# A change to a kernel

A Trainium2 kernel in Tile for eight cores. Each change is traced through the code before it is run; then its result is given, and at the end why.

## The inputs

From the reference program:

~~~python
D_MODEL = 1024
BATCH = 1
SEQ = 1024
DEPTH = 1
CHUNK = 64
N_META = 16
SWA_HEADS = 8
SWA_KV_HEADS = 2
SWA_HEAD_DIM = 64
SWA_WINDOW = 128
SWA_WIN_CHUNKS = SWA_WINDOW // CHUNK
MLA_HEADS = 4
MLA_NOPE = 128
MLA_ROPE = 64
MLA_V = 128
MLA_Q_LORA = 256
MLA_KV_LORA = 128
MLA_Q_BLOCK = 128
ROPE_BASE = 10000.0
REL_BUCKETS = 32
REL_MAX_DIST = 128
D_FF = 2816
EPS = 1e-6
NEG_INF = -1e30
SWA_Q_W = SWA_HEADS * SWA_HEAD_DIM
SWA_KV_W = SWA_KV_HEADS * SWA_HEAD_DIM
D_IN = SWA_Q_W + 2 * SWA_KV_W + MLA_Q_LORA + MLA_KV_LORA + MLA_ROPE
D_MIX_OUT = SWA_Q_W + MLA_HEADS * MLA_V
kernel_name = "hymba_swa_sink_mla_macaron"
_drawn_inputs = setup_float32
def setup_float32(seed: int = 0) -> dict:
    key = jax.random.key(0)
    ks = jax.random.split(key, 22)
    def nrm(k, shape, scale):
        return jax.random.normal(k, shape, jnp.float32) * scale
    def gain(k, shape):
        return 1.0 + 0.1 * jax.random.normal(k, shape, jnp.float32)
    return {
        "x": nrm(ks[0], (BATCH, SEQ, D_MODEL), 1.0),
        "meta_tokens": nrm(ks[1], (N_META, D_MODEL), 1.0),
        "g_ffn1": gain(ks[2], (DEPTH, D_MODEL)),
        "w1_gate": nrm(ks[3], (DEPTH, D_MODEL, D_FF), D_MODEL ** -0.5),
        "w1_up": nrm(ks[4], (DEPTH, D_MODEL, D_FF), D_MODEL ** -0.5),
        "w1_down": nrm(ks[5], (DEPTH, D_FF, D_MODEL), D_FF ** -0.5),
        "g_mix": gain(ks[6], (DEPTH, D_MODEL)),
        "w_in": nrm(ks[7], (DEPTH, D_MODEL, D_IN), D_MODEL ** -0.5),
        "sinks": nrm(ks[8], (DEPTH, SWA_HEADS), 1.0),
        "rel_bias": nrm(ks[9], (REL_BUCKETS, SWA_HEADS), 0.5),
        "g_q_lora": gain(ks[10], (DEPTH, MLA_Q_LORA)),
        "w_uq": nrm(ks[11], (DEPTH, MLA_Q_LORA, MLA_HEADS, MLA_NOPE + MLA_ROPE), MLA_Q_LORA ** -0.5),
        "g_kv_lora": gain(ks[12], (DEPTH, MLA_KV_LORA)),
        "w_uk": nrm(ks[13], (DEPTH, MLA_KV_LORA, MLA_HEADS, MLA_NOPE), MLA_KV_LORA ** -0.5),
        "w_uv": nrm(ks[14], (DEPTH, MLA_KV_LORA, MLA_HEADS, MLA_V), MLA_KV_LORA ** -0.5),
        "w_o": nrm(ks[15], (DEPTH, D_MIX_OUT, D_MODEL), D_MIX_OUT ** -0.5),
        "g_ffn2": gain(ks[16], (DEPTH, D_MODEL)),
        "w2_gate": nrm(ks[17], (DEPTH, D_MODEL, D_FF), D_MODEL ** -0.5),
        "w2_up": nrm(ks[18], (DEPTH, D_MODEL, D_FF), D_MODEL ** -0.5),
        "w2_down": nrm(ks[19], (DEPTH, D_FF, D_MODEL), D_FF ** -0.5),
        "g_final": gain(ks[20], (D_MODEL,)),
    }
def setup_float32(seed=0):
    import zlib
    import numpy as np
    out = dict(_drawn_inputs(seed))
    spreads = {}
    factors = {'sinks': 41.743, 'g_q_lora': 6.547, 'g_kv_lora': 4.594, 'rel_bias': 4.46, 'g_ffn2': 4.307}
    for name, (base, spread) in spreads.items():
        noise = np.random.default_rng([zlib.crc32(name.encode()), seed]).standard_normal(out[name].shape)
        drawn = base * np.exp(spread * noise) if base else spread * noise
        out[name] = __import__('jax').numpy.asarray(drawn.astype(out[name].dtype))
    for name, factor in factors.items():
        out[name] = (out[name] * factor).astype(out[name].dtype)
    return out
def setup_inputs():
    return {k: jnp.asarray(v).astype(jnp.bfloat16) for k, v in setup_float32(0).items()}
~~~

## The kernel

This version passes the check below. Parts that the changes do not touch are left out, as marked.

~~~python
import math
import ml_dtypes
import numpy as np
import concourse.bass as bass
import concourse.tile as tile
from concourse import mybir
from concourse.libnrt import PhysicalAddress, get_dma_mask_from_physical, logical_to_physical_core_id
BF = mybir.dt.bfloat16
F32 = mybir.dt.float32
F16 = mybir.dt.float16
ALU = mybir.AluOpType
ACTF = mybir.ActivationFunctionType
# ... lines 13 to 17 left out
NK = 1040
NB = 208
UW = 464
BIG = 60000.0
def input_shard_spec():
    return {
        "x": (None, PAIR, None),
        "meta_tokens": (PAIR, None),
        "w1_gate": (None, None, "hbm"),
        "w1_up": (None, None, "hbm"),
        "w1_down": (None, "hbm", None),
        "w2_gate": (None, None, "hbm"),
        "w2_up": (None, None, "hbm"),
# ... lines 31 to 36 left out
def _tables():
    inv = (np.float32(10000.0) ** (-np.arange(0, 64, 2, dtype=np.float32) / np.float32(64))).astype(np.float32)
    cs = np.zeros((8, 128, 130), np.float32)
    onehot = np.zeros((8, 32, UW), np.float32)
    bmask = np.zeros((8, 128, NB), np.float32)
    kmask = np.zeros((8, 2, NK), np.float32)
    for c in range(8):
# ... lines 44 to 46 left out
        cs[c] = np.concatenate([cos, cos, -sin, sin], axis=0)
# ... lines 48 to 61 left out
    return cs, onehot, bmask, kmask
def kernel(tc: tile.TileContext, ins: dict, outs: list) -> None:
    nc = tc.nc
    out = outs[0]
    cs_np, oh_np, bm_np, km_np = _tables()
    d_cs = nc.inline_tensor(cs_np, name="t_cs")
    d_oh = nc.inline_tensor(oh_np.astype(NPBF), name="t_oh")
    d_bm = nc.inline_tensor(bm_np.astype(NPBF), name="t_bm")
    d_km = nc.inline_tensor(km_np.astype(np.float16), name="t_km")
    d_id = nc.inline_tensor(np.eye(128).astype(NPBF), name="t_id")
    d_rev = nc.inline_tensor(np.eye(128)[::-1].copy().astype(NPBF), name="t_rev")
    ind = np.zeros((2, 512), np.float32)
    ind[0] = (np.arange(512) % 128 < 64)
# ... lines 75 to 80 stand in the diff
    with (
        tc.sbuf_pool(name="sb", bufs=1) as sb,
        tc.sbuf_pool(name="wk", bufs=2) as wk,
    ):
        def T(name, shape, dt=BF, tag=None):
            return sb.tile(shape, dt, name=name, tag=tag or name)
        ld = nc.sync.dma_start
        x2, mt = ins["x"][0], ins["meta_tokens"]
        xA, xB = T("xA", [128, 1024]), T("xB", [128, 1024])
        ident = T("ident", [128, 128])
        xm = T("xm", [4, 1024])
        g1b = T("g1b", [128, 8])
        tc.keep_in_program_order(nc.scalar.preload_act_table_set("natural_log_exp_and_others"))
# ... lines 94 to 106 stand in the diff
            for i in chunks:
                j0, w = GCH[i]
                for src, nm in ((wgate, "g"), (wup, "u")):
                    t = sb.tile([128, 8, w * 128], BF, name=f"w{n}{nm}{i}", tag=f"w{nm}{i}")
                    pat = "(p k) f -> p k f" if n == 1 else "(k p) f -> p k f"
                    ds.append(ld(t[:], src[0].rearrange(pat, k=8)[:, :, j0 * 128 : (j0 + w) * 128]))
                    ts[nm, i] = t
            return ts, ds
        def load_d(n, wdown):
            d, ds = [], []
            for i, (j0, w) in enumerate(DCH):
                t = sb.tile([128, w, 1024], BF, name=f"w{n}d{i}", tag=f"wd{i}")
                ds.append(ld(t[:], wdown[0, j0 * 128 : (j0 + w) * 128, :].rearrange("(j p) d -> p j d", p=128)))
                d.append(t)
            return d, ds
        def gpick(ts, nm, j):
            for i, (j0, w) in enumerate(GCH):
                if j0 <= j < j0 + w:
                    return ts[nm, i][:, :, (j - j0) * 128 : (j - j0 + 1) * 128]
        def dpick(ts, j):
            for t, (j0, w) in zip(ts, DCH):
                if j0 <= j < j0 + w:
                    return t[:, j - j0, :]
        relb, oh, bm = T("relb", [32, 8]), T("oh", [32, UW]), T("bm", [128, NB])
        gpid = nc.gpsimd.partition_id()
        def per_core(eng, t, d, p):
            eng.dma_start(t, d[:, :, :][bass.ds(p, 1)].rearrange("o p f -> (o p) f"))
# ... lines 134 to 141 stand in the diff
        xmo = T("xmo", [2, 1024])
        ld(xmo[:], mt[bass.ds(half * 2, 2), :])
        w1d, _ = load_d(1, ins["w1_down"])
        cs = T("cs", [128, 130], F32)
        per_core(nc.sync, cs[:], d_cs, pid)
        krx = T("krx", [66, NK], F16)
        per_core(nc.sync, krx[64:66], d_km, pid)
        qx = T("qx", [66, 512], F16)
        ld(qx[64:66], d_ind[:, :])
        fold = T("fold", [128, 128], F16)
        ld(fold[:], d_fold[:, :])
        rev = T("rev", [128, 128])
        ld(rev[:], d_rev[:, :])
        gb = T("gb", [128, 19])
        with nc.allow_non_contiguous_dma("small gains"):
            ld(gb[:, 0:8], ins["g_mix"][0].rearrange("(m p) -> p m", p=128))
            ld(gb[:, 8:16], ins["g_ffn2"][0].rearrange("(m p) -> p m", p=128))
            ld(gb[:, 16:18], ins["g_q_lora"][0].rearrange("(m p) -> p m", p=128))
            ld(gb[:, 18:19], ins["g_kv_lora"][0].rearrange("(m p) -> p m", p=128))
        win = T("win", [128, 8, 1216])
# ... lines 162 to 184 stand in the diff
        n2r = n2[:, 1]
        r2 = T("r2", [128, 1024])
        GROUP = [list(range(8))]
        def pair_send(cc, dst, src, sem):
            for arm in tc.SwitchCoreId([mybir.EngineType.Pool], n=128):
                me = arm.pa.phys
                pa = PhysicalAddress.from_phys(me ^ 1)
                cc.remote_dma(
                    dst, src, remote_sem=sem, pid=pa.pnc, routing_id=pa.rid,
                    dma_engine_mask=get_dma_mask_from_physical(me, me ^ 1),
# ... lines 195 to 204 stand in the diff
                return pool.tile(shape, dt, name=name, tag=tag, **kw)
            def rstd(r, ss, n):
                nc.scalar.activation(r, ss, ACTF.Ln, bias=epst[0 : ss.shape[0]], scale=1.0 / n)
# ... lines 208 to 271 stand in the diff
                    nc.tensor.matmul(pd[:], dpick(w1d, j)[:, m * 128 : (m + 1) * 128], hT[:, j, 130:260], start=j == 0, stop=j == 10)
                if m % 2:
                    nc.scalar.activation(s1[:, m, :], pd[:], ACTF.Copy, scale=0.5)
# ... lines 275 to 280 stand in the diff
            xmT = T("xmT", [128, 8, 2], F32)
            nc.vector.tensor_copy(xmT[:], pt[:])
# ... lines 283 to 370 stand in the diff
            psA_cm.__exit__(None, None, None)
        psS_cm = tc.psum_pool(name="psS", bufs=4, reuse_waits="tile")
        psS = psS_cm.__enter__()
        def t_tile(name, shape, dt=F32):
            return bank(psS, name, shape, dt, tag="t")
        def sc_tile(name, shape=[128, 2, 512]):
            return bank(psS, name, shape, F32, tag="sc", bufs=2)
        qa = T("qa", [128, 8, 128])
        nc.gpsimd.memset(qa[:], 0.0)
        rs8 = T("rs8", [128, 128], F32)
        nc.gpsimd.tensor_scalar(rs8[:], rs1[:, 0:128], 0.125, None, ALU.mult)
        vx, cm = T("vx", [128, 128]), T("cm", [128, 128], F16)
# ... lines 383 to 386 left out
        cqg, cqs = T("cqg", [128, 2, 128], F16), T("cqs", [128, 2, 128])
        qn, qt, ql = T("qn", [128, 4, 128], F16), T("qt", [128, 4, 128], F16), T("ql", [128, 4, 128], F16)
        rq, csq2 = T("rq", [128, 128], F32), T("csq2", [128, 128], F32)
        ckvR = ckvT[:].rearrange("p (r f) -> p r f", r=8)
        krR = krx[:].rearrange("p (r f) -> p r f", r=8)
        scale = 192.0 ** -0.5
        mixq, mix = T("mixq", [128, 1024]), T("mix", [128, 8, 128], tag="xmo")
        mx8, nm8, sm8, es8, ri8 = (T(n, [128, 8], F32) for n in ("mx8", "nm8", "sm8", "es8", "ri8"))
        psw = [T("psw%d" % a, [128, 4, 256], tag=("s1", "xown")[a]) for a in range(2)]
        for a in range(2):
            nc.gpsimd.memset(psw[a][:, :, NB:256], 0.0)
        ckv = T("ckv", [128, 9, 128], F16)
        pTs = [T("pTs%d" % a, [128, 4, 2, 128], tag=("sq1", "wkr")[a]) for a in range(2)]
        nmx, nms, sm, ri, mm = (T(n, [128, 4], F32) for n in ("nmx", "nms", "sm", "ri", "mm"))
        msb = T("msb", [128, 4, 16], F32)
        pm, pTm, ols = {}, {}, {}
        def proj2(name, c0, parts):
            p = t_tile(name, [128, 128])
            for i, n in enumerate(parts):
                for k in range(8):
                    nc.tensor.matmul(p[:], win[:, k, c0 : c0 + 128], n[:, k, 0:128], start=i + k == 0, stop=k == 7 and i == len(parts) - 1)
# ... lines 408 to 414 stand in the diff
        def swa_q(t):
            p = proj2("pqa", t * 128, (n1T,))
            nc.vector.tensor_tensor(qa[0:64, t, :], p[0:64], rs8[0:64], ALU.mult)
            nc.vector.tensor_tensor(qa[64:128, t + 4, :], p[64:128], rs8[64:128], ALU.mult)
        def q_norm():
            pqs = t_tile("pqs", [128, 128])
            for t in range(2):
                nc.tensor.matmul(pqs[:], ones[:], cqs[:, t, :], start=t == 0, stop=t == 1)
            rstd(rq[:], pqs[:], 256)
            nc.gpsimd.tensor_tensor(csq2[:], cs[:, 0:128], rq[:], ALU.mult)
        def q_nope():
            pn = t_tile("pn", [128, 4, 128])
            for h in range(4):
                for t in range(2):
                    nc.tensor.matmul(pn[:, h, :], wuq[:, t, h, 0:128], cqg[:, t, :], start=t == 0, stop=t == 1)
            nc.scalar.copy(qn[:], pn[:])
        def q_rope():
# ... lines 432 to 435 left out
            nc.vector.tensor_tensor(qt[:], pr[:], csq2[:].unsqueeze(1).to_broadcast([128, 4, 128]), ALU.mult)
        def q_latent():
            pl = t_tile("pl", [128, 4, 128])
            for h in range(4):
                nc.tensor.matmul(pl[:, h, :], wukT[:, h, :], qn[:, h, :], start=True, stop=True)
            nc.vector.tensor_tensor(ql[:], pl[:], rq[:].unsqueeze(1).to_broadcast([128, 4, 128]), ALU.mult)
        def q_fold():
            pqf = t_tile("pqf", [128, 512])
            nc.tensor.matmul(pqf[:], fold[:], qt[:].rearrange("p h q -> p (h q)"), start=True, stop=True)
            nc.scalar.copy(qx[0:64], pqf[0:64])
        def gathered():
            prev = (vpid + 7) % 8
            pv = kvall[:, bass.ds(prev, 1), :]
            nc.vector.tensor_copy(kband[:, 128:192], pv[:, 0, 0:64])
            nc.vector.tensor_copy(kband[:, 192:208].rearrange("p (r f) -> p r f", f=2), kvall[:, :, 64:66])
            nc.vector.tensor_copy(vx[:, 0:64], pv[:, 0, 66:130])
            nc.vector.tensor_copy(vx[:, 64:80].rearrange("p (r f) -> p r f", f=2), kvall[:, :, 130:132])
            nc.vector.tensor_copy(cm[:, 0:16].rearrange("p (r f) -> p r f", f=2), ckvR[:, :, 128:130])
        swt = {}
        def swa_scores(a):
            sc = sc_tile("sw").rearrange("p a (b c) -> p (a b) c", b=2)
            swt[a] = sc
            for i in range(4):
                nc.tensor.matmul(sc[:, i, 0:NB], rev[:], bias[:, 4 * a + i, :], start=True, stop=False)
                nc.tensor.matmul(sc[:, i, 0:NB], qa[:, 4 * a + i, :], kband[:], start=False, stop=True)
        def swa_exp(a):
            sc, c = swt[a], slice(4 * a, 4 * a + 4)
            nc.vector.tensor_reduce(mx8[:, c], sc[:, :, 0:NB], AX.X, ALU.max)
            nc.vector.tensor_tensor(mx8[:, c], mx8[:, c], snk[:, c], ALU.max)
            nc.vector.tensor_scalar(nm8[:, c], mx8[:, c], -1.0, None, ALU.mult)
            nc.gpsimd.tensor_tensor(es8[:, c], snk[:, c], nm8[:, c], ALU.add)
            for i in range(4):
                h = 4 * a + i
                nc.scalar.activation(psw[a][:, i, 0:NB], sc[:, i, 0:NB], ACTF.Exp, bias=nm8[:, h : h + 1])
            nc.scalar.activation(es8[:, c], es8[:, c], ACTF.Exp)
        def swa_turn(a):
            pt = t_tile("pts", [128, 4, 2, 128], BF)
            for i in range(4):
                for b in range(2):
                    nc.tensor.transpose(pt[:, i, b, :], psw[a][:, i, b * 128 : (b + 1) * 128], ident[:])
            nc.scalar.copy(pTs[a][:], pt[:])
        def swa_values(a):
# ... lines 478 to 482 left out
            nc.vector.tensor_tensor(sm8[:, c], pos[:, :, 64], es8[:, c], ALU.add)
            nc.vector.reciprocal(ri8[:, c], sm8[:, c])
            nc.vector.tensor_tensor(mixq[:, a * 256 : (a + 1) * 256].rearrange("p (h d) -> p h d", h=4), pos[:, :, 0:64],
                                    ri8[:, c].unsqueeze(2).to_broadcast([128, 4, 64]), ALU.mult)
        def swa_mix():
            pt = t_tile("ptmx", [128, 4, 128], BF)
            for k in range(4):
                nc.tensor.transpose(pt[:, k, :], mixq[:, k * 128 : (k + 1) * 128], ident[:])
            nc.vector.tensor_copy(mix[:, 0:4, :], pt[:])
        def turn_v():
            pt = t_tile("ptv", [128, 2, 128], BF)
            nc.tensor.transpose(pt[:, 0, :], vband[:, 0:128], ident[:])
            nc.tensor.transpose(pt[:, 1, :], vx[:], ident[:])
            nc.scalar.copy(vT[:, :, :, 0:64], pt[:].rearrange("p b (a d) -> p b a d", a=2))
        def turn_ckv():
            pt = t_tile("ptc", [128, 8, 128], F16)
            for i in range(8):
                nc.tensor.transpose(pt[:, i, :], ckvR[:, i, 0:128], identh[:])
            nc.vector.tensor_copy(ckv[:, 0:8, :], pt[:])
            pt = t_tile("ptc9", [128, 128], F16)
            nc.tensor.transpose(pt[:], cm[:], identh[:])
            nc.vector.tensor_copy(ckv[:, 8, :], pt[:])
        def mla_meta():
            pt = t_tile("ptms", [128, 4, 16])
            for h in range(4):
                o = pt[:, h, :].rearrange("p (r f) -> p r f", f=2)
                nc.tensor.matmul(o, ql[:, h, :], ckvR[:, :, 128:130], start=True, stop=False)
                nc.tensor.matmul(o, qx[:, h * 128 : (h + 1) * 128], krR[:, :, 128:130], start=False, stop=True)
            nc.vector.tensor_copy(msb[:], pt[:])
            nc.vector.tensor_reduce(mm[:], msb[:], AX.X, ALU.max)
        def mla_scores(h):
            sc = sc_tile("sc")
            hs = slice(h, h + 1)
# ... lines 516 to 519 left out
            nc.vector.tensor_reduce(nmx[:, hs], sc[:], AX.XY, ALU.max)
            nc.vector.tensor_scalar(nms[:, hs], nmx[:, hs], mm[:, hs], -scale, ALU.max, ALU.mult)
            p = T("p%d" % (h % 2), [128, 1152], F16)
            pm[h] = p
            nc.gpsimd.memset(p[:, NK:1152], 0.0)
            nc.scalar.activation(p[:, 1024:NK], msb[:, h, :], ACTF.Exp, bias=nms[:, hs], scale=scale)
            nc.scalar.activation(p[:, 0:1024].rearrange("p (a b) -> p a b", a=2), sc[:], ACTF.Exp, bias=nms[:, hs], scale=scale, accum_out=sm[:, hs])
        def mla_turn(h):
            p, hs = pm[h], slice(h, h + 1)
            pT = wk.tile([128, 9, 128], F16, name="pT", tag="pT")
            pTm[h] = pT
            pt = t_tile("ptp", [128, 8, 128], F16)
            for i in range(8):
                nc.tensor.transpose(pt[:, i, :], p[:, i * 128 : (i + 1) * 128], identh[:])
            p9 = t_tile("p9", [128, 128], F16)
            nc.tensor.transpose(p9[:], p[:, 1024:1152], identh[:])
            nc.vector.tensor_copy(pT[:, 0:8, :], pt[:])
            nc.vector.tensor_copy(pT[:, 8, :], p9[:])
            s2m = wk.tile([128, 1], F32, name="s2m", tag="s2m")
            nc.vector.tensor_reduce(s2m[:], p[:, 1024:NK], AX.X, ALU.add)
            nc.vector.tensor_tensor(sm[:, hs], sm[:, hs], s2m[:], ALU.add)
            nc.vector.reciprocal(ri[:, hs], sm[:, hs])
        def mla_values(h):
# ... lines 543 to 545 left out
            ols[h] = wk.tile([128, 128], BF, name="ol", tag="ol")
            nc.scalar.copy(ols[h][:], po[:])
        def mla_up(h):
            pu = t_tile("puv", [128, 128])
            nc.tensor.matmul(pu[:], ols[h][:], wuv[:, h, :], start=True, stop=True)
            nc.scalar.activation(mixq[:, 512 + h * 128 : 640 + h * 128], pu[:], ACTF.Copy, scale=ri[:, h : h + 1])
        def mla_mix(h):
            pt = t_tile("ptm2", [128, 128], BF)
            nc.tensor.transpose(pt[:], mixq[:, 512 + h * 128 : 640 + h * 128], ident[:])
            nc.vector.tensor_copy(mix[:, 4 + h, :], pt[:])
        pwo = []
        def wo_add(k, c):
            nc.tensor.matmul(pwo[c][:], mix[:, k, :], wo[:, k, c * 512 : (c + 1) * 512], start=k == 0, stop=k == 7)
        def residual(c):
# ... lines 560 to 566 stand in the diff
            swa_q(0)
            swa_q(1)
            q_norm()
            q_nope()
            swa_q(2)
            swa_q(3)
            q_rope()
            q_latent()
# ... lines 575 to 579 left out
        with tc.collective(replica_groups=GROUP, shared_outs=[n2r, r2[:], yall[:]], sems=9) as cc:
            s_n2, s_r2, *s_y = cc.sems
            with tc.manual_schedule(engines=ORDERED):
# ... lines 583 to 600 left out
                pwo.append(sc_tile("pwo0", [128, 512]))
# ... lines 602 to 612 left out
                pwo.append(sc_tile("pwo1", [128, 512]))
# ... lines 614 to 628 left out
            h2b = T("h2b", [128, 1024], tag="xB")
            nc.vector.tensor_copy(h2b[:, 0:512], pwo[0][:])
            nc.scalar.copy(h2b[:, 512:1024], pwo[1][:])
            ss2, r3 = T("ss2", [128, 2], F32), T("r3", [128, 1], F32)
            for c in range(2):
                j2 = wk.tile([128, 512], BF, name="j2", tag="jA")
                nc.scalar.activation(j2[:], h2b[:, c * 512 : (c + 1) * 512], ACTF.Square, accum_out=ss2[:, c : c + 1])
            n2u = T("n2u", [128, 8, 128], tag="n1T")
            for c in range(2):
                pt = t_tile("ptn", [128, 4, 128], BF)
                for m in range(4):
                    nc.tensor.transpose(pt[:, m, :], h2b[:, (4 * c + m) * 128 : (4 * c + m + 1) * 128], ident[:])
                nc.vector.tensor_tensor(n2u[:, 4 * c : 4 * c + 4, :], pt[:], gf2[:, 4 * c : 4 * c + 4].unsqueeze(2).to_broadcast([128, 4, 128]), ALU.mult)
            nc.vector.tensor_tensor(r3[:], ss2[:, 0:1], ss2[:, 1:2], ALU.add)
            rstd(r3[:], r3[:], 1024)
            tc.keep_in_program_order(nc.scalar.preload_act_table(ACTF.Silu))
            dg3 = T("dg3", [128, 128], F16)
            nc.vector.tensor_scalar(dg3[:], ident[:], r3[:], None, ALU.mult)
            pr3 = t_tile("pr3", [128, 128])
            nc.tensor.matmul(pr3[:], ones[:], dg3[:], start=True, stop=True)
            rs3 = T("rs3", [128, 128], F32)
            nc.vector.tensor_copy(rs3[:], pr3[:])
            for c in range(2):
                nc.vector.tensor_tensor(n2[:, 0, 4 * c : 4 * c + 4, :], n2u[:, 4 * c : 4 * c + 4, :],
                                        rs3[:].unsqueeze(1).to_broadcast([128, 4, 128]), ALU.mult)
            psS_cm.__exit__(None, None, None)
            psB_cm = tc.psum_pool(name="psB", bufs=8, reuse_waits="tile")
            psB = psB_cm.__enter__()
            pair_send(cc, n2r, n2[:, 0], s_n2)
            w2d, _ = load_d(2, ins["w2_down"])
            gfin = T("gfin", [128, 1024])
            gf_ap = ins["g_final"][:]
            ld(gfin[:], bass.AP(gf_ap.tensor, gf_ap.offset, [[0, 128], [1, 1024]]))
            h2h = T("h2h", [128, 11, 256], tag="hT")
            def gu2(j, who):
                n = 256 if who is None else 128
                pg, pu = bank(psB, "pg2", [128, n]), bank(psB, "pu2b", [128, n])
                g, u = gpick(w2, "g", j), gpick(w2, "u", j)
                for w, p in ((g, pg), (u, pu)):
# ... lines 668 to 670 left out
                sg = wk.tile([128, 256], F32, name="sg2", tag="sg")
                if who == 0:
                    gs = wk.tile([128, 2, 128], F32, name="gs", tag="gs")
# ... lines 674 to 679 left out
                c0 = 0 if who is None else who * 128
# ... lines 681 to 699 left out
            hg = T("hg", [128, 1024], F32)
# ... lines 701 to 716 left out
            for arm in tc.SwitchCoreId([mybir.EngineType.Pool], n=256):
                node, rank = arm.node_id_4, arm.logical % 8
                phys = [logical_to_physical_core_id(arm.logical - rank + r, node, trn_type="TRN2") for r in range(8)]
                if rank == 0:
                    for r in range(1, 8):
                        inc = bin(get_dma_mask_from_physical(phys[r], phys[0])).count("1")
                        cc.wait_inc(s_y[r - 1], inc, acquire=[yall[:, r, :]])
                else:
                    pa = PhysicalAddress.from_phys(phys[0], node_id=node)
                    cc.remote_dma(
                        yall[:, rank, :], y[:], remote_sem=s_y[rank - 1], pid=pa.pnc, routing_id=pa.rid,
# ... lines 728 to 734 left out
~~~

## The check

Each version is built for the chip and then run in the instruction-level simulator with its race detector on. The run must end, and the outputs must be finite and agree with the reference within bounds. A version can fail by a data race, a semaphore race, a deadlock, NaN or inf, wrong values, a read of memory that it has not written, or a refusal by the build. The simulator fills memory that was never written with NaN and refuses most reads of bytes that still belong to an earlier tile. Tile gives a tile its slot at its first write; tiles of one tag take their slots in the order in which the code first writes them, while other ready work may be reordered; a deadlock over slots is found when the kernel is built.

## Change 1, to the kernel above

~~~diff
--- before.py
+++ after.py
@@ -75,6 +75,7 @@
     ind[1] = 1 - ind[0]
     d_fold = nc.inline_tensor(np.tile(np.eye(64), (2, 2)).astype(np.float16), name="t_fold")
     d_ind = nc.inline_tensor((BIG * ind).astype(np.float16), name="t_ind")
+    ORDERED = {mybir.EngineType.PE, mybir.EngineType.DVE, mybir.EngineType.Activation}
     sync_dep = mybir.DependencyInfo(mybir.DependencyClass.Sync, mybir.DependencyReason.DATA)
     def after(dma, gate):
         tc.add_manual_dep(dma.ins, gate.ins.name, sync_dep, reason="load order")
@@ -94,13 +95,13 @@
         ld(xA[:], x2[0:128, :])
         ld(ident[:], d_id[:, :])
         ld(xB[:], x2[128:256, :])
-        ld(xm[:], mt[:, :])
-        ld(g1b[:], ins["g_ffn1"][0].rearrange("(p k) -> p k", k=8))
+        nc.gpsimd.dma_start(g1b[:], ins["g_ffn1"][0].rearrange("(p k) -> p k", k=8))
+        nc.gpsimd.dma_start(xm[:], mt[:, :])
         vpid = nc.vector.partition_id()
         vhalf = vpid % 2
         pid = nc.sync.partition_id()
         half = pid % 2
-        GCH = [(0, 2), (2, 3), (5, 3), (8, 3)]
+        GCH = [(0, 1), (1, 1), (2, 3), (5, 3), (8, 3)]
         DCH = [(0, 3), (3, 4), (7, 4)]
         def load_gu(n, wgate, wup, chunks):
             ts, ds = {}, []
@@ -134,8 +135,8 @@
         nc.gpsimd.dma_start(relb[:], ins["rel_bias"][:, :])
         per_core(nc.gpsimd, oh[:], d_oh, gpid)
         per_core(nc.gpsimd, bm[:], d_bm, gpid)
-        w1, _ = load_gu(1, ins["w1_gate"], ins["w1_up"], range(2))
-        w1x, _ = load_gu(1, ins["w1_gate"], ins["w1_up"], [2, 3])
+        w1, _ = load_gu(1, ins["w1_gate"], ins["w1_up"], range(3))
+        w1x, _ = load_gu(1, ins["w1_gate"], ins["w1_up"], [3, 4])
         w1.update(w1x)
         xown = T("xown", [128, 1024])
         ld(xown[:], x2[bass.ds(half * 128, 128), :])
@@ -162,23 +163,18 @@
         win_src = ins["w_in"][0].rearrange("(k p) n -> p k n", p=128)
         ld(win[:, :, 512:1216], win_src[:, :, 512:1216])
         wuq = T("wuq", [128, 2, 4, 192])
-        ld(wuq[:], ins["w_uq"][0].rearrange("(k p) h e -> p k h e", p=128))
         wuk = T("wuk", [128, 4, 128])
-        ld(wuk[:], ins["w_uk"][0])
         snk = T("snk", [128, 8])
-        sk_ap = ins["sinks"][:, :]
-        ld(snk[:], bass.AP(sk_ap.tensor, sk_ap.offset, [[0, 128], [1, 8]]))
         epst = T("epst", [128, 1], F32)
         nc.vector.memset(epst[:], EPS)
         g1 = T("g1", [128, 8], F32)
-        nc.gpsimd.tensor_copy(g1[:], g1b[:])
         identh = T("identh", [128, 128], F16)
-        nc.vector.tensor_copy(identh[:], ident[:])
+        nc.gpsimd.tensor_copy(identh[:], ident[:])
         ident2, ones = T("ident2", [128, 128]), T("ones", [128, 128])
         nc.gpsimd.memset(ones[:], 1.0)
         gf = T("gf", [128, 19], F32)
         gmix, gf2, gq, gkv = gf[:, 0:8], gf[:, 8:16], gf[:, 16:18], gf[:, 18:19]
-        r1, s1 = T("r1", [128, 8, 130]), T("s1", [128, 8, 130])
+        r1 = T("r1", [128, 8, 130])
         ckvT = T("ckvT", [128, NK], F16)
         kvall = T("kvall", [128, 8, 132])
         n2 = T("n2", [128, 2, 8, 128])
@@ -195,10 +191,10 @@
                 )
             cc.wait_inc(sem, 16, acquire=[dst])
         with tc.collective(
-            replica_groups=GROUP, shared_outs=[r1[:], ckvT[:], krx[0:64], kvall[:]], sems=2,
+            replica_groups=GROUP, shared_outs=[r1[:], ckvT[:], krx[0:64], kvall[:]], sems=4,
         ) as cc:
-            s_r1, s_kv = cc.sems
-            psA_cm = tc.psum_pool(name="psA", bufs=8, reuse_waits="tile")
+            s_r1, s_kv, s_kr, s_ck = cc.sems
+            psA_cm = tc.psum_pool(name="psA", bufs=7, reuse_waits="tile")
             psA = psA_cm.__enter__()
             def bank(pool, name, shape, dt=F32, tag="b", bufs=None):
                 kw = {} if bufs is None else {"bufs": bufs}
@@ -208,64 +204,103 @@
                 nc.scalar.activation(r, r, ACTF.Exp, scale=-0.5)
             warm = T("warm", [128, 512], tag="sq1")
             nc.vector.memset(warm[:], 0.0)
-            pwm = bank(psA, "pwm", [128, 512])
-            for _ in range(17):
+            pwm = bank(psA, "pwm", [128, 512], tag="x", bufs=1)
+            for _ in range(6):
                 nc.tensor.matmul(pwm[:], warm[:, 0:128], warm[:], start=True, stop=True)
+            xT = T("xT", [128, 8, 260], tag="hg")
+            xnT = T("xnT", [128, 8, 260], F16)
+            rsx = T("rsx", [128, 260], F32, tag="qn")
             jA, jV = wk.tile([128, 512], BF, name="jA", tag="jA"), wk.tile([128, 512], BF, name="jV", tag="jV")
             ssx, rx = T("ssx", [128, 2, 3], F32), T("rx", [128, 3], F32)
-            nc.vector.memset(ssx[:], 1.0)
-            for i, (src, n) in enumerate(((xA, 128), (xB, 128), (xm, 4))):
+            dgA, dgB, dgm = T("dgA", [128, 128], F16), T("dgB", [128, 128], F16), T("dgm", [4, 4], F16)
+            onesh = T("onesh", [128, 128], F16)
+            nc.gpsimd.memset(onesh[:], 1.0)
+            split = lambda t: t.rearrange("p k (h c) -> p k h c", h=2)
+            row = lambda t: t.rearrange("p (h c) -> p h c", h=2)
+            def squares(i, src, n):
                 nc.scalar.activation(jA[0:n], src[:, 0:512], ACTF.Square, accum_out=ssx[0:n, 0, i : i + 1])
                 nc.vector.scalar_tensor_tensor(jV[0:n], src[:, 512:1024], 1.0, src[:, 512:1024], ALU.mult, ALU.mult, accum_out=ssx[0:n, 1, i : i + 1])
-            nc.vector.tensor_tensor(rx[:], ssx[:, 0, :], ssx[:, 1, :], ALU.add)
-            rstd(rx[:], rx[:], 1024)
-            dgA, dgB, dgm = T("dgA", [128, 128], F16), T("dgB", [128, 128], F16), T("dgm", [4, 4], F16)
-            nc.vector.tensor_scalar(dgA[:], ident[:], rx[:, 0:1], None, ALU.mult)
-            nc.vector.tensor_scalar(dgB[:], ident[:], rx[:, 1:2], None, ALU.mult)
-            nc.vector.tensor_scalar(dgm[:], ident[0:4, 0:4], rx[0:4, 2:3], None, ALU.mult)
+            with tc.manual_schedule(engines=ORDERED):
+                nc.vector.memset(ssx[:], 1.0)
+                squares(0, xA, 128)
+                nc.vector.tensor_copy(g1[:], g1b[:])
+                ptx = [bank(psA, "ptx", [128, 2, 2, 128], BF) for _ in range(4)]
+                for h, src in ((0, xA), (1, xB)):
+                    for k in range(8):
+                        nc.tensor.transpose(ptx[k // 2][:, k % 2, h, :], src[:, k::8], ident[:])
+                ptm = bank(psA, "ptm", [128, 8, 2, 2], BF)
+                for k in range(8):
+                    nc.tensor.transpose(ptm[:, k].rearrange("p a b -> p (a b)"), xm[:, k::8], ident[0:4, 0:4])
+                gk = g1[:].unsqueeze(2).unsqueeze(3)
+                for i in range(4):
+                    dst = split(xT[:, 2 * i : 2 * i + 2, :])[:, :, :, 0:128]
+                    if i % 2:
+                        for k in range(2):
+                            nc.scalar.activation(dst[:, k], ptx[i][:, k], ACTF.Copy, scale=g1[:, 2 * i + k : 2 * i + k + 1])
+                    else:
+                        nc.vector.tensor_tensor(dst, ptx[i][:], gk[:, 2 * i : 2 * i + 2].to_broadcast([128, 2, 2, 128]), ALU.mult)
+                        if i == 0:
+                            nc.vector.tensor_tensor(split(xT[:])[:, :, :, 128:130], ptm[:], gk.to_broadcast([128, 8, 2, 2]), ALU.mult)
+                squares(1, xB, 128)
+                squares(2, xm, 4)
+                nc.vector.tensor_tensor(rx[:], ssx[:, 0, :], ssx[:, 1, :], ALU.add)
+                rstd(rx[:], rx[:], 1024)
+                tc.keep_in_program_order(nc.scalar.preload_act_table(ACTF.Silu))
+                nc.vector.tensor_scalar(dgA[:], ident[:], rx[:, 0:1], None, ALU.mult)
+                nc.vector.tensor_scalar(dgB[:], ident[:], rx[:, 1:2], None, ALU.mult)
+                nc.vector.tensor_scalar(dgm[:], ident[0:4, 0:4], rx[0:4, 2:3], None, ALU.mult)
+            def normalise_x():
+                prs = bank(psA, "prs", [128, 260], tag="x", bufs=1)
+                nc.tensor.matmul(prs[:, 0:128], onesh[:], dgA[:], start=True, stop=True)
+                nc.tensor.matmul(row(prs)[:, :, 128:130], onesh[0:4, :], dgm[:], start=True, stop=True)
+                nc.tensor.matmul(prs[:, 130:258], onesh[:], dgB[:], start=True, stop=True)
+                nc.vector.tensor_copy(rsx[:], prs[:])
+                nc.gpsimd.tensor_tensor(split(xnT[:])[:, :, :, 128:130], split(xT[:])[:, :, :, 128:130],
+                                        row(rsx)[:, :, 128:130].unsqueeze(1).to_broadcast([128, 8, 2, 2]), ALU.mult)
+                for k in range(8):
+                    nc.vector.scalar_tensor_tensor(row(xnT[:, k, :])[:, :, 0:128], ptx[k // 2][:, k % 2], g1[:, k : k + 1],
+                                                   row(rsx)[:, :, 0:128], ALU.mult, ALU.mult)
             bias = T("bias", [128, 8, NB])
-            pb = bank(psA, "pb", [8, UW])
-            nc.tensor.matmul(pb[:], relb[:], oh[:], start=True, stop=True)
-            ub = T("ub", [8, UW])
-            nc.scalar.copy(ub[:], pb[:])
-            ud = tc.dram_tile([8, UW], BF, name="ud")
-            nc.gpsimd.dma_start(ud[:, :], ub[:])
-            with nc.allow_non_contiguous_dma("toeplitz"):
-                for c0, n, o in ((0, 128, 64), (128, 64, 0), (192, 16, 320)):
-                    nc.gpsimd.dma_start(bias[:, :, c0 : c0 + n], bass.AP(ud.tensor, ud.offset + o, [[1, 128], [UW, 8], [1, n]]))
-            nc.gpsimd.tensor_tensor(bias[:], bias[:], bm[:].unsqueeze(1).to_broadcast([128, 8, NB]), ALU.add)
-            xnT = T("xnT", [128, 8, 260], F16)
-            pt = bank(psA, "ptm", [128, 8, 2, 2])
-            for k in range(8):
-                nc.tensor.matmul(pt[:, k].rearrange("p a b -> p (a b)"), xm[:, k::8], dgm[:], start=True, stop=True)
-            nc.vector.tensor_tensor(
-                xnT[:].rearrange("p k (h c) -> p k h c", h=2)[:, :, :, 128:130], pt[:],
-                g1[:].unsqueeze(2).unsqueeze(3).to_broadcast([128, 8, 2, 2]), ALU.mult)
-            for k in range(8):
-                pt = bank(psA, "ptx", [128, 2, 128])
-                nc.tensor.matmul(pt[:, 0, :], xA[:, k::8], dgA[:], start=True, stop=True)
-                nc.tensor.matmul(pt[:, 1, :], xB[:, k::8], dgB[:], start=True, stop=True)
-                dst = xnT[:, k, :].rearrange("p (h c) -> p h c", h=2)[:, :, 0:128]
-                if k % 2:
-                    nc.scalar.activation(dst, pt[:], ACTF.Copy, scale=g1[:, k : k + 1])
+            def relative_bias():
+                pb = bank(psA, "pb", [8, UW], tag="x", bufs=1)
+                nc.tensor.matmul(pb[:], relb[:], oh[:], start=True, stop=True)
+                ub = T("ub", [8, UW], tag="qt")
+                nc.vector.tensor_copy(ub[:], pb[:])
+                ud = tc.dram_tile([8, UW], BF, name="ud")
+                nc.gpsimd.dma_start(ud[:, :], ub[:])
+                with nc.allow_non_contiguous_dma("toeplitz"):
+                    for c0, n, o in ((0, 128, 64), (128, 64, 0), (192, 16, 320)):
+                        nc.gpsimd.dma_start(bias[:, :, c0 : c0 + n], bass.AP(ud.tensor, ud.offset + o, [[1, 128], [UW, 8], [1, n]]))
+            hT = T("hT", [128, 11, 260])
+            def gate_up(w, j, x, name):
+                p = bank(psA, name, [128, 260])
+                for k in range(8):
+                    nc.tensor.matmul(p[:], gpick(w1, w, j)[:, k, :], x[:, k, :], start=k == 0, stop=k == 7)
+                return p
+            def hidden(j, pg, pu, raw):
+                sg = wk.tile([128, 260], F32, name="sg", tag="sg")
+                if raw:
+                    gs = T("gs1_%d" % j, [128, 2, 260], F32, tag="s1")
+                    nc.vector.tensor_tensor(gs[:, 0], pg[:], rsx[:], ALU.mult)
+                    nc.vector.tensor_tensor(gs[:, 1], pu[:], rsx[:], ALU.mult)
+                    pg, pu = gs[:, 0], gs[:, 1]
                 else:
-                    nc.vector.tensor_scalar(dst, pt[:], g1[:, k : k + 1], None, ALU.mult)
-            tc.keep_in_program_order(nc.scalar.preload_act_table(ACTF.Silu))
-            hT = T("hT", [128, 11, 260])
-            for j in range(11):
-                pg, pu = bank(psA, "pg", [128, 260]), bank(psA, "pu", [128, 260])
-                g, u = gpick(w1, "g", j), gpick(w1, "u", j)
-                for k in range(8):
-                    nc.tensor.matmul(pg[:], g[:, k, :], xnT[:, k, :], start=k == 0, stop=k == 7)
-                for k in range(8):
-                    nc.tensor.matmul(pu[:], u[:, k, :], xnT[:, k, :], start=k == 0, stop=k == 7)
-                sg = wk.tile([128, 260], F32, name="sg", tag="sg")
-                nc.scalar.activation(sg[:], pg[:], ACTF.Silu)
+                    pg, pu = pg[:], pu[:]
+                nc.scalar.activation(sg[:], pg, ACTF.Silu)
                 nc.vector.tensor_tensor(hT[:, j, bass.ds(vhalf * 130, 130)], sg[:, 0:130], pu[:, 0:130], ALU.mult)
                 nc.vector.tensor_tensor(hT[:, j, bass.ds(130 - vhalf * 130, 130)], sg[:, 130:260], pu[:, 130:260], ALU.mult)
+            with tc.manual_schedule(engines=ORDERED):
+                first = [[gate_up(w, j, xT, "p" + w) for w in "gu"] for j in range(2)]
+                normalise_x()
+                for j in range(2):
+                    hidden(j, *first[j], True)
+                relative_bias()
+                for j in range(2, 11):
+                    hidden(j, gate_up("g", j, xnT, "pg"), gate_up("u", j, xnT, "pu"), False)
             tc.keep_in_program_order(nc.scalar.preload_act_table_set("natural_log_exp_and_others"))
             nc.gpsimd.tensor_copy(gf[:], gb[:])
             nc.gpsimd.tensor_scalar(ident2[:], ident[:], 2.0, None, ALU.mult)
+            s1 = T("s1", [128, 8, 130])
             for m in range(8):
                 pd = bank(psA, "pdp", [128, 130])
                 for j in range(11):
@@ -275,6 +310,7 @@
                 else:
                     nc.vector.tensor_scalar(s1[:, m, :], pd[:], 0.5, None, ALU.mult)
             pair_send(cc, r1[:], s1[:], s_r1)
+            nc.gpsimd.tensor_tensor(bias[:], bias[:], bm[:].unsqueeze(1).to_broadcast([128, 8, NB]), ALU.add)
             pt = bank(psA, "ptmo", [128, 8, 2], BF)
             for k in range(8):
                 nc.tensor.transpose(pt[:, k, :], xmo[:, k * 128 : (k + 1) * 128], ident[0:2, 0:2])
@@ -283,88 +319,94 @@
             nc.vector.tensor_tensor(r1[:, :, 128:130], r1[:, :, 128:130], xmT[:], ALU.add)
             n1T, n1L = T("n1T", [128, 8, 130]), T("n1L", [128, 8, 130], tag="xm")
             h1b, sq1 = T("h1b", [128, 8, 130]), T("sq1", [128, 8, 130])
-            for m in range(8):
-                pd = bank(psA, "pdo", [128, 130])
-                for j in range(11):
-                    nc.tensor.matmul(pd[:], dpick(w1d, j)[:, m * 128 : (m + 1) * 128], hT[:, j, 0:130], start=j == 0, stop=False)
-                nc.tensor.matmul(pd[:, 0:128], xown[:, m * 128 : (m + 1) * 128], ident2[:], start=False, stop=True)
-                h = wk.tile([128, 130], F32, name="h1", tag="h1", bufs=3)
-                gate = nc.vector.scalar_tensor_tensor(h[:], pd[:], 0.5, r1[:, m, :], ALU.mult, ALU.add)
-                gate1 = gate if m == 0 else gate1
-                nc.scalar.activation(n1T[:, m, :], h[:], ACTF.Copy, scale=gmix[:, m : m + 1])
-                nc.scalar.activation(sq1[:, m, :], h[:], ACTF.Square)
-                nc.vector.scalar_tensor_tensor(n1L[:, m, :], h[:], gmix[:, m : m + 1], n1T[:, m, :], ALU.mult, ALU.subtract)
-                nc.gpsimd.tensor_copy(h1b[:, m, :], h[:])
-            qld = []
-            for h in range(8):
-                c0 = (h % 4) * 128 + (h // 4) * 64
-                qld.append(ld(win[:, :, c0 : c0 + 64], win_src[:, :, h * 64 : (h + 1) * 64]))
-            for d in qld:
-                after(d, gate1)
             wkr, wqr = T("wkr", [128, 8, 128]), T("wqr", [128, 2, 4, 128])
             nc.gpsimd.tensor_copy(wkr[:, :, 0:64], win[:, :, 1152:1216])
             nc.gpsimd.tensor_copy(wkr[:, :, 64:96], win[:, :, 1184:1216])
             nc.gpsimd.tensor_copy(wkr[:, :, 96:128], win[:, :, 1152:1184])
+            def proj(name, lhs, parts=(n1T,)):
+                p = bank(psA, name, [128, 130])
+                for i, n in enumerate(parts):
+                    for k in range(8):
+                        nc.tensor.matmul(p[:], lhs(k), n[:, k, :], start=i + k == 0, stop=k == 7 and i == len(parts) - 1)
+                return p
+            rs1, css, rkv = T("rs1", [128, 130], F32), T("css", [128, 130], F32), T("rkv", [128, 130], F32)
+            kt, cr, csq = T("kt", [128, 130], F16), T("cr", [128, 130], F32), T("csq", [128, 130])
+            krs, ckvs, kvs = T("krs", [64, 130], F16), T("ckvs", [128, 130], F16), T("kvs", [128, 2, 66])
+            kband, vband = T("kband", [128, NB]), T("vband", [128, NB])
+            wukT = T("wukT", [128, 4, 128])
+            with tc.manual_schedule(engines=ORDERED):
+                hs = []
+                def low(m):
+                    nc.vector.scalar_tensor_tensor(n1L[:, m, :], hs[m][:], gmix[:, m : m + 1], n1T[:, m, :], ALU.mult, ALU.subtract)
+                for m in range(8):
+                    pd = bank(psA, "pdo", [128, 130])
+                    for j in range(11):
+                        nc.tensor.matmul(pd[:], dpick(w1d, j)[:, m * 128 : (m + 1) * 128], hT[:, j, 0:130], start=j == 0, stop=False)
+                    nc.tensor.matmul(pd[:, 0:128], xown[:, m * 128 : (m + 1) * 128], ident2[:], start=False, stop=True)
+                    h = wk.tile([128, 130], F32, name="h1", tag="h1", bufs=4)
+                    hs.append(h)
+                    gate = nc.vector.scalar_tensor_tensor(h[:], pd[:], 0.5, r1[:, m, :], ALU.mult, ALU.add)
+                    gate1 = gate if m == 0 else gate1
+                    nc.scalar.activation(n1T[:, m, :], h[:], ACTF.Copy, scale=gmix[:, m : m + 1])
+                    nc.scalar.activation(sq1[:, m, :], h[:], ACTF.Square)
+                    if m:
+                        low(m - 1)
+                    nc.gpsimd.tensor_copy(h1b[:, m, :], h[:])
+                low(7)
+                pss = bank(psA, "pss", [128, 130])
+                for m in range(8):
+                    nc.tensor.matmul(pss[:], ones[:], sq1[:, m, :], start=m == 0, stop=m == 7)
+                rstd(rs1[:], pss[:], 1024)
+                nc.gpsimd.tensor_tensor(css[:], cs[:], rs1[:], ALU.mult)
+                pc = proj("pc", lambda k: win[:, k, 1024:1152], (n1T, n1L))
+                nc.vector.tensor_tensor(cr[:], pc[:], rs1[:], ALU.mult)
+                nc.scalar.activation(csq[:], cr[:], ACTF.Square)
+                pkv = [proj("pkv", lambda k: win[:, k, c0 : c0 + 128]) for c0 in (512, 640)]
+                pcs = bank(psA, "pcs", [128, 130])
+                nc.tensor.matmul(pcs[:], ones[:], csq[:], start=True, stop=True)
+                for i in range(2):
+                    nc.vector.tensor_tensor(kvs[:, i, :], pkv[i][:, 64:130], rs1[:, 64:130], ALU.mult)
+                rstd(rkv[:], pcs[:], 128)
+                pk = proj("pk", lambda k: wkr[:, k, :])
+                nc.vector.tensor_tensor(kband[:, 0:128], pkv[0][:, 0:128], rs1[:, 0:128], ALU.mult)
+                gate2 = nc.vector.scalar_tensor_tensor(ckvs[:], cr[:], gkv, rkv[:], ALU.mult, ALU.mult)
+                nc.vector.tensor_tensor(kt[:], pk[:], css[:], ALU.mult)
+                pkf = bank(psA, "pkf", [128, 130])
+                nc.tensor.matmul(pkf[:], fold[:], kt[:], start=True, stop=True)
+                nc.scalar.copy(krs[:], pkf[0:64])
+                nc.vector.tensor_tensor(vband[:, 0:128], pkv[1][:, 0:128], rs1[:, 0:128], ALU.mult)
+                pw = bank(psA, "pw", [128, 512], BF)
+                for h in range(4):
+                    nc.tensor.transpose(pw[:, h * 128 : (h + 1) * 128], wuk[:, h, :], ident[:])
+                nc.scalar.copy(wukT[:], pw[:].rearrange("p (h n) -> p h n", h=4))
+            qld = [ld(wuk[:], ins["w_uk"][0]), ld(wuq[:], ins["w_uq"][0].rearrange("(k p) h e -> p k h e", p=128))]
+            for h in range(8):
+                c0 = (h % 4) * 128 + (h // 4) * 64
+                qld.append(ld(win[:, :, c0 : c0 + 64], win_src[:, :, h * 64 : (h + 1) * 64]))
+            sk_ap = ins["sinks"][:, :]
+            qld.append(ld(snk[:], bass.AP(sk_ap.tensor, sk_ap.offset, [[0, 128], [1, 8]])))
+            for d in qld:
+                after(d, gate1)
             nc.gpsimd.tensor_copy(wqr[:, :, :, 0:64], wuq[:, :, :, 128:192])
             nc.gpsimd.tensor_copy(wqr[:, :, :, 64:96], wuq[:, :, :, 160:192])
             nc.gpsimd.tensor_copy(wqr[:, :, :, 96:128], wuq[:, :, :, 128:160])
-            pw = bank(psA, "pw", [128, 1024], BF)
-            for h in range(4):
-                nc.tensor.transpose(pw[:, h * 128 : (h + 1) * 128], wuk[:, h, :], ident[:])
-            wukT = T("wukT", [128, 4, 128])
-            nc.scalar.copy(wukT[:], pw[:, 0:512].rearrange("p (h n) -> p h n", h=4))
-            def proj(name, lhs, w=130, parts=(n1T,)):
-                p = bank(psA, name, [128, w])
-                for i, n in enumerate(parts):
-                    for k in range(8):
-                        nc.tensor.matmul(p[:], lhs(k), n[:, k, 0:w], start=i + k == 0, stop=k == 7 and i == len(parts) - 1)
-                return p
-            pk = proj("pk", lambda k: wkr[:, k, :])
-            pss = bank(psA, "pss", [128, 130])
-            for m in range(8):
-                nc.tensor.matmul(pss[:], ones[:], sq1[:, m, :], start=m == 0, stop=m == 7)
-            rs1 = T("rs1", [128, 130], F32)
-            rstd(rs1[:], pss[:], 1024)
-            pc = proj("pc", lambda k: win[:, k, 1024:1152], 130, (n1T, n1L))
-            css = T("css", [128, 130], F32)
-            nc.gpsimd.tensor_tensor(css[:], cs[:], rs1[:], ALU.mult)
-            kt = T("kt", [128, 130], F16)
-            cr = T("cr", [128, 130], F32)
-            nc.vector.tensor_tensor(cr[:], pc[:], rs1[:], ALU.mult)
-            nc.vector.tensor_tensor(kt[:], pk[:], css[:], ALU.mult)
-            csq = T("csq", [128, 130])
-            nc.scalar.activation(csq[:], cr[:], ACTF.Square)
-            kvs = T("kvs", [128, 2, 66])
-            kband, vband = T("kband", [128, NB]), T("vband", [128, NB])
-            for i, (c0, dst) in enumerate(((512, kband), (640, vband))):
-                p = proj("pkv", lambda k: win[:, k, c0 : c0 + 128])
-                nc.vector.tensor_tensor(kvs[:, i, :], p[:, 64:130], rs1[:, 64:130], ALU.mult)
-                nc.vector.tensor_tensor(dst[:, 0:128], p[:, 0:128], rs1[:, 0:128], ALU.mult)
-            pkf = bank(psA, "pkf", [128, 130])
-            nc.tensor.matmul(pkf[:], fold[:], kt[:], start=True, stop=True)
-            krs = T("krs", [64, 130], F16)
-            nc.scalar.copy(krs[:], pkf[0:64])
-            pcs = bank(psA, "pcs", [128, 130])
-            nc.tensor.matmul(pcs[:], ones[:], csq[:], start=True, stop=True)
-            rkv = T("rkv", [128, 130], F32)
-            rstd(rkv[:], pcs[:], 128)
-            ckvs = T("ckvs", [128, 130], F16)
-            gate2 = nc.vector.scalar_tensor_tensor(ckvs[:], cr[:], gkv, rkv[:], ALU.mult, ALU.mult)
-            cc.remote_dma_broadcast_einops(
-                krx[0:64].rearrange("p (r f) -> p r f", r=8), krs[:], remote_sem=s_kv, repeat="R p f -> S p R f")
-            cc.remote_dma_broadcast_einops(
-                kvall[:], kvs[:].rearrange("p a b -> p (a b)"), remote_sem=s_kv, repeat="R p f -> S p R f")
-            cc.remote_dma_broadcast_einops(
-                ckvT[:].rearrange("p (r f) -> p r f", r=8), ckvs[:], remote_sem=s_kv, repeat="R p f -> S p R f")
-            cc.wait_inc(s_kv, 48, acquire=[ckvT[:], krx[0:64], kvall[:]])
+            for dst, src, sem in (
+                (kvall[:], kvs[:].rearrange("p a b -> p (a b)"), s_kv),
+                (ckvT[:].rearrange("p (r f) -> p r f", r=8), ckvs[:], s_ck),
+                (krx[0:64].rearrange("p (r f) -> p r f", r=8), krs[:], s_kr),
+            ):
+                cc.remote_dma_broadcast_einops(dst, src, remote_sem=sem, repeat="R p f -> S p R f")
+            cc.wait_inc(s_kv, 16, acquire=[kvall[:]])
+            cc.wait_inc(s_ck, 16, acquire=[ckvT[:]])
+            cc.wait_inc(s_kr, 16, acquire=[krx[0:64]])
             wuv = T("wuv", [128, 4, 128])
-            w2, w2ds = load_gu(2, ins["w2_gate"], ins["w2_up"], [0])
+            w2, w2ds = load_gu(2, ins["w2_gate"], ins["w2_up"], [0, 1])
             w2ds.append(ld(wuv[:], ins["w_uv"][0]))
             wo = T("wo", [128, 8, 1024])
             wo_src = ins["w_o"][0].rearrange("(t p) n -> p t n", p=128)
             w2ds.append(ld(wo[:, 0:4, :], wo_src[:, 0:4, :]))
             w2ds.append(ld(wo[:, 4:8, :], wo_src[:, 4:8, :]))
-            w2x, ds = load_gu(2, ins["w2_gate"], ins["w2_up"], [1, 2, 3])
+            w2x, ds = load_gu(2, ins["w2_gate"], ins["w2_up"], [2, 3, 4])
             w2.update(w2x)
             for d in w2ds + ds:
                 after(d, gate2)
@@ -408,7 +450,7 @@
             return p
         def latent_q(t):
             p = proj2("pq", 768 + t * 128, (n1T, n1L))
-            cqr = wk.tile([128, 128], F32, name="cqr", tag="h1", bufs=3)
+            cqr = wk.tile([128, 128], F32, name="cqr", tag="h1", bufs=4)
             nc.vector.tensor_tensor(cqr[:], p[:], rs1[:, 0:128], ALU.mult)
             nc.scalar.activation(cqg[:, t, :], cqr[:], ACTF.Copy, scale=gq[:, t : t + 1])
             nc.scalar.activation(cqs[:, t, :], cqr[:], ACTF.Square)
@@ -560,7 +602,6 @@
             for m in range(4):
                 nc.tensor.matmul(pwo[c][:, m * 128 : (m + 1) * 128], h1b[:, 4 * c + m, 0:128], ident[:], start=False, stop=False)
         yall = T("yall", [128, 8, 1024], tag="win")
-        ORDERED = {mybir.EngineType.PE, mybir.EngineType.DVE, mybir.EngineType.Activation}
         with tc.manual_schedule(engines=ORDERED):
             latent_q(0)
             latent_q(1)
~~~

### Trace

1. Hunks in order.
- `ORDERED` moves to the top.
- `g1b` and `xm` load from gpsimd; `GCH` becomes five chunks, (0,1),(1,1),(2,3),(5,3),(8,3).
- `load_gu(1, …)` is split as `range(3)` and `[3, 4]`.
- The early loads of `wuq`, `wuk`, `snk` and the `g1` copy go; `identh` is made on gpsimd; `s1` is declared later.
- The collective has `sems=4`; `psA` has `bufs=7`.
- The front end is rewritten: `pwm`, `prs`, `pb` use tag "x" with one buffer; `ptx` ×4, `ptm` and the gate/up banks use tag "b"; `xT` takes tag "hg", `rsx` "qn", `ub` "qt", `gs1_j` "s1".
- The bias-plus-mask add moves after `pair_send`.
- The middle block goes under `manual_schedule`, `h1` gets 4 buffers, and the `wuk` transposes move inside it; the loads of `wuk`, `wuq`, the q columns and `snk` follow it.
- Three broadcasts get a semaphore each; `w2` loads become `[0, 1]` and `[2, 3, 4]`; `cqr` uses `bufs=4`; the old `ORDERED` goes.

2. Chunks. `GCH` covers j = 0, 1, 2–4, 5–7, 8–10, which is 11 blocks. `gpick(w1, w, 0)` finds chunk 0 and `gpick(w1, w, 10)` finds chunk 4. `w1.update(w1x)` joins all five, and `w2` does the same. Every key read exists.

3. Shared SBUF tags. `xT` needs 8·260·2 = 4160 bytes against 4096 for `hg`; `rsx` 1040 against 1024 for `qn`; `ub` 928 against 1024 for `qt`; `gs1_j` 2·260·4 = 2080, equal to `s1`. Does `gs1_1` block on `gs1_0`? The readers of `gs1_0` are the Silu and the two DVE products in `hidden(0)`, all earlier in code than the first write in `hidden(1)`. The rotation can move.

4. Front-end arithmetic. `xm[:, k::8]` is [4, 128], so each transpose gives [128, 4] into `ptm[:, k]`. All banks there are BF like their inputs, with dense even runs of 4 or 128. `prs` columns are filled as 0:128, {128:130, 258:260}, 130:258, so all 260 are written before `rsx` copies them. `onesh[0:4, :]` with `dgm` contracts over 4 partitions. gpsimd reads only `xT` and `rsx`, both SBUF, which respects the PSUM page's statement in the Trainium skill that GpSimd cannot touch PSUM. Each DVE instruction here takes at most one PSUM tensor, such as `ptx` in `normalise_x`, and `pg` or `pu` in the raw `hidden`. Operands are legal.

5. PSUM banks in the first two `manual_schedule` blocks. The pool is `bufs=7` for tag "b" and `bufs=1` for "x", eight banks in all, the whole of PSUM per partition. Each tile is padded to a bank, so the 1024-byte `ptx` takes a full slot. First writes on tag "b" in code order:
- `ptx[0..3]`: slots 0 to 3.
- `ptm`: slot 4.
- `first`, j=0: `pg` slot 5, `pu` slot 6.
- `first`, j=1: `pg` needs a free slot, then `pu` needs another.

6. Who frees a slot for `pg` at j=1? `ptm` has one reader, `nc.vector.tensor_tensor(split(xT[:])[:, :, :, 128:130], ptm[:], …)` in the i == 0 branch. It depends only on the transposes and `g1`, so slot 4 comes back and `pg` at j=1 takes it.

7. Who frees a slot for `pu` at j=1? Do the `ptx` banks end with the copies into `xT`? No: `normalise_x` reads them again, `nc.vector.scalar_tensor_tensor(row(xnT[:, k, :])[:, :, 0:128], ptx[k // 2][:, k % 2], …, row(rsx)…)`. So slots 0 to 3 stay held until those DVE instructions. They need `rsx`, written by `nc.vector.tensor_copy(rsx[:], prs[:])`, which needs three PE matmuls into `prs`. Slots 5, 6 and 4 hold `pg`/`pu` of j=0 and `pg` of j=1, whose readers are in `hidden(j, *first[j], True)`, and those also need `rsx`.

8. Can PE issue the `prs` matmuls before `pu` at j=1? The list `first = [[gate_up(w, j, xT, "p" + w) for w in "gu"] for j in range(2)]` completes all four accumulations before `normalise_x()` is called. Both stand inside `tc.manual_schedule(engines=ORDERED)`, and `ORDERED` contains PE, so PE follows code order. Demand is 4 `ptx` + 4 gate/up = 8 banks against 7. The cycle is: `pu` at j=1 waits for a tag-"b" release; every release waits for `rsx`; `rsx` waits for `prs`; `prs` is queued on PE behind `pu` at j=1. The "x" bank freed by `pwm` cannot serve, since `gate_up` uses the default tag "b". The cycle exists on every schedule.

9. Remaining: `wuk`. The removed hunk drops `ld(wuk[:], ins["w_uk"][0])`. Inside the middle block stands `nc.tensor.transpose(pw[:, h * 128 : (h + 1) * 128], wuk[:, h, :], ident[:])`, and the only load left, `qld = [ld(wuk[:], …)`, comes after the block. Dependencies follow trace order, so the transposes read a tile that nothing has yet written, and the load becomes a write after a read. `wukT` then feeds `q_latent`. This is a second fault, a read of unwritten memory. `wuq` and `snk` differ: the printed reads, `wqr`, `q_nope` and the SWA functions, come after their loads.

10. Semaphores. Formerly three broadcasts met `cc.wait_inc(s_kv, 48, …)`, 16 each. Now `s_kv`, `s_ck` and `s_kr` each receive one broadcast and wait for 16, and each acquires its own destination. `sems=4` matches the four names unpacked. This agrees.

11. `h1` rotation. At trip m, `low(m - 1)` reads `hs[m-1]` after the write of h for m. Trip 4 reuses the slot of trip 0, whose last readers are `low(0)` at trip 1, ACT and gpsimd copies. Four buffers suffice. The tag keeps `bufs=4` in `latent_q`.

12. Bias. The toeplitz DMAs write `bias` in `relative_bias`, and the gpsimd mask add follows in code order, with Tile supplying the wait. `ub` is written by DVE from `pb` before its DMA. Nothing is lost here.

13. Weighing. Two faults appear. The slot cycle of steps 5 to 8 lies earlier in PE order and is met while slots are allocated at build time. The `wuk` read of step 9 lies later on PE and would show only if scheduling got past the front end, unless tracing itself refuses it; the printed lines do not show such a refusal. The forecast is a deadlock over PSUM slots at `pu` for j=1.

Verdict before the run: it deadlocks (chance of passing: 3 in 100).

### Result

The version deadlocked.

~~~text
concourse.bass_interp.DeadlockException: Deadlock detected!
Tile pu_299 (needed by I-300, InstMatmult from kernel.py::278) is waiting for a slot of tag 'b' of pool 'psA' (bufs=7); all of that tag's slots are held by pg_272, pg_290, ptx_220, ptx_221, ptx_222, ptx_223, pu_281.
Tile p0_1425 (needed by I-1426, InstMemset from kernel.py::566) is waiting for a slot of tag 'p0' (without tag= or offset=, a tile's tag is its name) of pool 'sb' (bufs=1); all of that tag's slots are held by p0_1341.
Tile p1_1475 (needed by I-1476, InstMemset from kernel.py::566) is waiting for a slot of tag 'p1' (without tag= or offset=, a tile's tag is its name) of pool 'sb' (bufs=1); all of that tag's slots are held by p1_1362.
Tile psw1_1124 (needed by I-1126, InstMemset from kernel.py::439) is waiting for a slot of tag 'xown' of pool 'sb' (bufs=1); all of that tag's slots are held by xown_143.
Tile w2d0_1767 (needed by I-1768, InstDMACopy from kernel.py::120) is waiting for a slot of tag 'wd0' of pool 'sb' (bufs=1); all of that tag's slots are held by w1d0_147.
Tile w2d1_1769 (needed by I-1770, InstDMACopy from kernel.py::120) is waiting for a slot of tag 'wd1' of pool 'sb' (bufs=1); all of that tag's slots are held by w1d1_149.
Tile w2d2_1771 (needed by I-1772, InstDMACopy from kernel.py::120) is waiting for a slot of tag 'wd2' of pool 'sb' (bufs=1); all of that tag's slots are held by w1d2_151.
If the tiles on a line above must be live at the same time, raise bufs= for their tag or give some of them another tag.
Core 0, ins I-301, InstMatmult from kernel.py::278 deadlocked waiting for instruction I-300, InstMatmult from kernel.py::278 to start in instruction I-301
Core 0, ins I-302, InstMatmult from kernel.py::278 deadlocked waiting for instruction I-301, InstMatmult from kernel.py::278 to start in instruction I-302
Core 0, ins I-309, InstMatmult from kernel.py::254 deadlocked waiting for instruction I-307, InstMatmult from kernel.py::278 to start in instruction I-309
[cut]
~~~

## Trying a fix

Steps 5 to 8 found this: I-300 wants a bank for `pu_299`, while four `ptx`, `pg_272`, `pu_281` and `pg_290` hold all 7. A repair must issue `normalise_x()` before that fourth group, keeping every raw group. Step 9's `wuk` load must precede its transposes, still behind `gate1`.

~~~diff
--- before.py
+++ after.py
@@ -291,6 +291,7 @@
                 nc.vector.tensor_tensor(hT[:, j, bass.ds(130 - vhalf * 130, 130)], sg[:, 130:260], pu[:, 130:260], ALU.mult)
             with tc.manual_schedule(engines=ORDERED):
-                first = [[gate_up(w, j, xT, "p" + w) for w in "gu"] for j in range(2)]
+                first = [[gate_up(w, 0, xT, "p" + w) for w in "gu"], [gate_up("g", 1, xT, "pg")]]
                 normalise_x()
+                first[1].append(gate_up("u", 1, xT, "pu"))
                 for j in range(2):
                     hidden(j, *first[j], True)
@@ -354,4 +355,5 @@
                     nc.gpsimd.tensor_copy(h1b[:, m, :], h[:])
                 low(7)
+                qld = [ld(wuk[:], ins["w_uk"][0])]
                 pss = bank(psA, "pss", [128, 130])
                 for m in range(8):
@@ -380,5 +382,5 @@
                     nc.tensor.transpose(pw[:, h * 128 : (h + 1) * 128], wuk[:, h, :], ident[:])
                 nc.scalar.copy(wukT[:], pw[:].rearrange("p (h n) -> p h n", h=4))
-            qld = [ld(wuk[:], ins["w_uk"][0]), ld(wuq[:], ins["w_uq"][0].rearrange("(k p) h e -> p k h e", p=128))]
+            qld.append(ld(wuq[:], ins["w_uq"][0].rearrange("(k p) h e -> p k h e", p=128)))
             for h in range(8):
                 c0 = (h % 4) * 128 + (h // 4) * 64
~~~

Before `normalise_x()` the tag holds 4 + 2 + 1 = 7 banks. The `prs` matmuls then run, `rsx` is written, and the DVE products free `ptx[0]` for the fourth group. The `wuk` load now precedes its readers and adds no cycle, since `gate1` stands earlier. The risks are a sync load traced inside the ordered block, the SBUF total, and a later fault that the build never reached; none is visible in the printed lines. Chance of passing: 77 in 100.

The patched version passed the check.

The run confirms that the patched version builds and passes; it was not run on a chip. The patch cures the cycle. It is not the only repair that keeps every raw group, as the "must" above says: `normalise_x` could read `xT`, which already holds the product with `g1`, so that the copies into `xT` would free the `ptx` banks. That form was not run. The patch gives up one overlap: the `pu` group of j = 1 now stands behind the `prs` matmuls on PE, while three raw groups still precede them. The `wuk` hunk was not tested alone, so it is not proven. The old early place of that load would also do, at the price of the deferral behind `gate1`.

## Why change 1 failed

The rule comes from the message and the code: a tile needs a free slot of its own tag, and a manually scheduled engine keeps code order, so the wait never ends when every release of a slot depends on work that is queued behind it. Here the releases are DVE reads, and all of them depend on the `prs` matmuls queued on PE behind the waiting group. Before the change no manual schedule stood there, and each `ptx` tile had one round of readers.

The second rule is that dependencies follow trace order: a read traced before its load does not wait for it. The early `wuk` load protected those transposes.

On a chip. The build stops while the instructions are being ordered, so no program exists and nothing reaches a chip.

The trace in hindsight. The forecast before the first run was right, and for the real cause. Steps 5 to 8 decided it, and the holder list matches them exactly. The second fault, step 9's `wuk` transposes traced before their load, was not reached in the failing run. The patched version traces the load first, but what the fault alone would have reported was not run. The other slot lines, such as `psw1` on 'xown' and `w2d0` on 'wd0', are likely tiles queued behind the same stall. The patched version leaves the semaphores, the `h1` buffers and the bias hunks unchanged.

To carry over. When a change keeps tiles live for longer inside a manually ordered schedule, count the live tiles of that tag at each first write. Where all slots are held, check that at least one release can happen without any work, on whichever engine, that is ordered behind the waiting write. When it moves a load, check that every reader is still traced after it.
